# A change to a kernel

A Trainium2 kernel in Tile for eight cores. Each change is traced through the code before it is run; then its result is given, and at the end why.

## The inputs

From the reference program:

~~~python
D_MODEL = 1024
BATCH = 1
SEQ = 512
DEPTH = 1
HEAD_DIM = 64
GDN_HEADS = 6
GDN_CONV = 4
GDN_CHUNK = 64
GDN_WIDTH = GDN_HEADS * HEAD_DIM
NSA_HEADS = 6
NSA_KV_HEADS = 2
NSA_GROUP = NSA_HEADS // NSA_KV_HEADS
NSA_WIDTH = NSA_HEADS * HEAD_DIM
NSA_KV_WIDTH = NSA_KV_HEADS * HEAD_DIM
CMP_LEN = 32
CMP_STRIDE = 16
CMP_HIDDEN = 256
SEL_BLOCK = 64
SEL_TOPK = 16
WINDOW = 512
Q_BLOCK = 128
FORCED_SCORE = 1e4
POOL_WINDOWS = (2, 4, 8, 16)
POOL_GROUP_DIM = 64
POOL_WIDTH = 4 * POOL_GROUP_DIM
D_MIX = GDN_WIDTH + NSA_WIDTH + POOL_WIDTH
IN_SPLITS = (3 * GDN_WIDTH, GDN_WIDTH, GDN_HEADS, GDN_HEADS, NSA_WIDTH, 6 * NSA_KV_WIDTH, 3 * NSA_HEADS, POOL_WIDTH)
D_IN = 3 * GDN_WIDTH + GDN_WIDTH + GDN_HEADS + GDN_HEADS + NSA_WIDTH + 6 * NSA_KV_WIDTH + 3 * NSA_HEADS + POOL_WIDTH
D_FF = 4 * D_MODEL
EPS = 1e-6
kernel_name = "hymba_gdn_nsa_pool_hybrid"
~~~

The reference program's inputs, by name, type and shape, before any split over the cores:

~~~text
x: bfloat16 [1, 512, 1024]
norm_mix: bfloat16 [1, 1024]
w_in: bfloat16 [1, 1024, 2974]
conv_w: bfloat16 [1, 4, 1152]
a_log: bfloat16 [1, 6]
dt_bias: bfloat16 [1, 6]
gdn_norm: bfloat16 [1, 64]
nsa_q_norm: bfloat16 [1, 64]
nsa_k_norm: bfloat16 [1, 3, 64]
cmp_pos: bfloat16 [1, 2, 32, 64]
cmp_w1: bfloat16 [1, 2, 2048, 256]
cmp_w2: bfloat16 [1, 2, 256, 64]
pool_w: bfloat16 [1, 4, 64, 64]
pool_scale: bfloat16 [1, 256]
w_out: bfloat16 [1, 1024, 1024]
norm_ffn: bfloat16 [1, 1024]
w_ffn1: bfloat16 [1, 1024, 4096]
w_ffn2: bfloat16 [1, 4096, 1024]
~~~

## The kernel

This version passes the check below. Parts that the changes do not touch are left out, as marked.

~~~python
import numpy as np
import ml_dtypes
from concourse import mybir
import concourse.bass as bass
AX = ("core_a", "core_b", "hbm")
RG = [list(range(8))]
BF = mybir.dt.bfloat16
F16 = mybir.dt.float16
F32 = mybir.dt.float32
AF = mybir.ActivationFunctionType
OP = mybir.AluOpType
AL = mybir.AxisListType
NEG = -1.0e30
NTAB = 576 + 264
NCT = 128 + 384 + 64 + 64 + 128 + 64 + 64 + 64 + 128 + 128
def input_shard_spec():
    return {"w_ffn1": (None, None, AX), "w_ffn2": (None, AX, None)}
def _tables():
    p = np.arange(128)
    b = ml_dtypes.bfloat16
    i64 = np.arange(64)
    s, c = i64[:, None], i64[None, :]
# ... lines 23 to 28 left out
    def put(m):
        nonlocal o
        ct[0:m.shape[0], o:o + m.shape[1]] = m
        o += m.shape[1]
# ... lines 33 to 35 left out
        for hf in range(2):
# ... lines 37 to 53 left out
        pc = np.zeros((128, 132), np.float32)
# ... lines 55 to 71 left out
def kernel(tc, ins, outs):
    nc = tc.nc
    V, S, G, T = nc.vector, nc.scalar, nc.gpsimd, nc.tensor
# ... lines 75 to 82 left out
    with contextlib.ExitStack() as st:
# ... lines 84 to 88 left out
        pd = st.enter_context(tc.psum_pool(name="pd", bufs=1))
        def PA(shape, dt=F32, nm="a"):
            return pa.tile(shape, dt, name=nm, tag="a")
        def PB(shape, dt=F32, nm="b"):
            return pb.tile(shape, dt, name=nm, tag="b")
        def PC(shape, dt=F32, nm="c"):
            return pc_.tile(shape, dt, name=nm, tag="c")
        def PD(shape, dt=F32, nm="d"):
            return pd.tile(shape, dt, name=nm, tag="d")
        def act(o, i, f, **k):
            return S.activation(out=o, in_=i, func=f, **k)
        E = mybir.EngineType
        st.enter_context(tc.block(schedule_with_timeline_sim=True))
        st.enter_context(tc.manual_schedule(engines={E.SP}))
        scr = sb.tile([128, 256], BF, name="scr")
        V.memset(scr[:], 0.0)
        def warm(rhs, n):
            wz = PD([128, 512], F32, "wz")
            for i in range(n):
                T.matmul(wz[:, 0:rhs.shape[-1]], lhsT=scr[:, 0:128], rhs=rhs, start=True, stop=True)
        S.preload_act_table_set("natural_log_exp_and_others")
        xin = sb.tile([128, 4, 1024], BF, name="xin", tag="TG1")
        xr = ins["x"].rearrange("o (t p) d -> p (o t) d", p=128)
        cb = sb.tile([128, 128], BF, name="cb")
        nrow = sb.tile([8, 128], BF, name="nrow")
        crow = sb.tile([36, 128], BF, name="crow")
# ... lines 115 to 120 left out
        ident = cb[:, 0:128]
        win = ins["w_in"]
        wt = sb.tile([128, 3, 8, 128], BF, name="wt", tag="TG7")
# ... lines 124 to 141 left out
        vrow = sb.tile([32, 128], BF, name="vrow")
# ... lines 143 to 149 left out
        ab = sb.tile([64, 2, 6], BF, name="ab")
        sp.dma_start(out=ab[:, 0, :], in_=ins["a_log"][0:1, :].to_broadcast([64, 6]))
        sp.dma_start(out=ab[:, 1, :], in_=ins["dt_bias"][0:1, :].to_broadcast([64, 6]))
        ct = sb.tile([128, NCT], BF, name="ct")
        sp.dma_start(out=ct[:], in_=ct_d[:, :])
        tab = sb.tile([128, NTAB], BF, name="tab")
        sp.dma_start(out=tab[:], in_=tab_d[bass.ds(pid, 1)].rearrange("o p c -> (o p) c"))
        mk = tab[:, 0:576]
        pc = tab[:, 576:840].bitcast(F32)
# ... lines 159 to 167 left out
        bones = ct[:, 1088:1216]
        prow = sb.tile([64, 128], BF, name="prow")
        sp.dma_start(out=prow[:].rearrange("p (a d) -> p a d", a=2),
                     in_=ins["cmp_pos"].rearrange("o k i d -> (o k i) d").unsqueeze(1).to_broadcast([64, 2, 64]))
        w2t = sb.tile([128, 2, 2, 64], BF, name="w2t")
        xo = sb.tile([64, 1024], BF, name="xo")
        xoT = sb.tile([128, 8, 64], BF, name="xoT")
        pw = sb.tile([128, 2, 128], BF, name="pw")
        G.memset(pw[:], 0.0)
        def load_wo(i):
            sp.dma_start(out=wo[:, 2 * i:2 * i + 2], in_=ins["w_out"][0, 256 * i:256 * i + 256].rearrange("(k p) d -> p k d", p=128))
        def load_small():
            sp.dma_start(out=w2t[:].rearrange("p c k d -> p (c k) d"), in_=ins["cmp_w2"][0].rearrange("c (k p) d -> p (c k) d", p=128))
            sp.dma_start(out=xo[:], in_=ins["x"][0, bass.ds(pid * 64, 64), :])
            for hf in range(2):
                sp.dma_start(out=pw[64 * hf:64 * hf + 64, :, 64 * hf:64 * hf + 64],
                             in_=ins["pool_w"][0, hf:4:2].rearrange("g c d -> c g d"))
        w1t = sb.tile([128, 2, 16, 256], BF, name="w1t", tag="TG4")
        wo = sb.tile([128, 8, 1024], BF, name="wo", tag="TG5")
        def load_w1(c, j):
            sp.dma_start(out=w1t[64 * j:64 * j + 64, c],
                         in_=ins["cmp_w1"][0, c, 1024 * j:1024 * j + 1024].rearrange("(i d) h -> d i h", d=64))
        load_w1(0, 0)
        eps = sb.tile([128, 1], F32, name="eps")
        V.memset(eps[:], 1e-6)
        sAs = [sb.tile([128, 8, 67], BF, name=f"sA{t}") for t in range(2)]
        for t in range(2):
            V.memset(sAs[t][:, 0, 0:3], 0.0)
        kcn = sb.tile([128, 32], BF, name="kcn")
        V.memset(kcn[:], 0.0)
        pv = V.partition_id()
        def rstd_small(o, ss, n, p=128):
            t_ = wk.tile([128, 16], F32, name="rs_t")
            w_ = o.shape[-1]
            act(t_[0:p, 0:w_], ss, AF.Ln, scale=1.0 / n, bias=eps[0:p, :])
            act(o, t_[0:p, 0:w_], AF.Exp, scale=-0.5)
        def sigm(o, i, p, shape, nm, e=None):
            act(o, i, AF.Exp, scale=-1.0)
            (e or V).tensor_scalar(out=o, in0=o, scalar1=1e18, scalar2=None, op0=OP.min)
            act(o, o, AF.Ln, bias=1.0)
            act(o, o, AF.Exp, scale=-1.0)
        front = tc.manual_schedule(engines={E.PE, E.Activation, E.DVE, E.Pool})
        front.__enter__()
        ss = sb.tile([128, 4], F32, name="ss")
        rs = sb.tile([128, 4], F32, name="rs")
        hT = sb.tile([128, 8, 512], BF, name="hT", tag="TG2")
        ncol = sb.tile([128, 8], BF, name="ncol")
        ncf = sb.tile([128, 8], F32, name="ncf")
        vcol = sb.tile([128, 32], F32, name="vcol")
        hps = {}
        def sq_act(t):
            jk = wk.tile([128, 1024], BF, name="jk")
            act(jk[:], xin[:, t, :], AF.Square, accum_out=ss[:, t:t + 1])
        def sq_dve(t):
            jk = wk.tile([128, 1024], BF, name="jk")
            V.scalar_tensor_tensor(out=jk[:], in0=xin[:, t, :], scalar=1.0, in1=xin[:, t, :],
                                   op0=OP.mult, op1=OP.mult, accum_out=ss[:, t:t + 1])
        def tr_(t):
            hps[t] = PA([128, 8, 128], BF, "hps")
            for k in range(8):
                T.transpose(hps[t][:, k, :], xin[:, t, 128 * k:128 * k + 128], ident)
        def hcp(t, e, k0=0, k1=8):
            e(out=hT[:, k0:k1, 128 * t:128 * t + 128], in_=hps[t][:, k0:k1, :])
        def wscale(e, t, k0, k1):
            e.tensor_tensor(out=wt[:, t, k0:k1, :], in0=wt[:, t, k0:k1, :],
                            in1=ncol[:, k0:k1].unsqueeze(2).to_broadcast([128, k1 - k0, 128]), op=OP.mult)
        def inproj(ps, t, ks=range(8), c0=0, c1=512, first=0, last=7):
            pv_ = ps[:].rearrange("p a b -> p (a b)") if len(ps.shape) == 3 else ps[:]
            for k in ks:
                T.matmul(pv_[:, c0:c1], lhsT=wt[:, t, k, :], rhs=hT[:, k, c0:c1], start=(k == first), stop=(k == last))
        dg = sb.tile([128, 9, 4, 128], BF, name="dg", tag="TG3")
        def diag(e, i0, i1):
            if e is S:
                for i in range(i0, i1):
                    for k in range(4):
                        act(dg[:, i, k, :], ident, AF.Copy, scale=ccol[:, 9 * k + i:9 * k + i + 1])
            else:
                n = i1 - i0
                e.tensor_tensor(out=dg[:, i0:i1], in0=ident.unsqueeze(1).unsqueeze(1).to_broadcast([128, n, 4, 128]),
                                in1=ccb[:].rearrange("p (k i) -> p i k", k=4)[:, i0:i1, :].unsqueeze(3).to_broadcast([128, n, 4, 128]),
                                op=OP.mult)
        def sacopy(t, ip):
            V.tensor_tensor(out=sAs[t][:, :, 3:67], in0=ip[:], in1=rsb[:].rearrange("p (a b) -> p a b", b=64), op=OP.mult)
            V.tensor_copy(out=sAs[t][:, 1:8, 0:3], in_=sAs[t][:, 0:7, 64:67])
        ccol = sb.tile([128, 36], F32, name="ccol")
        ccb = sb.tile([128, 36], BF, name="ccb")
        rhl = sb.tile([128, 2, 4], BF, name="rhl")
        rsb = sb.tile([128, 512], F32, name="rsb")
# ... lines 256 to 262 left out
        V.tensor_copy(out=ncol[:], in_=nps[:])
        cps = PB([128, 36], BF, "ccps")
        T.transpose(cps[:], crow[:], ident[0:36, 0:36])
        V.tensor_copy(out=ccb[:], in_=cps[:])
        hcp(1, V.tensor_copy)
        V.tensor_copy(out=ccol[:], in_=ccb[:])
        V.tensor_copy(out=ncf[:], in_=ncol[:])
# ... lines 270 to 278 left out
        psg = PC([128, 512], F32, "ipg")
        def rs_bcast(t0, t1):
            rstd_small(rs[:, t0:t1], ss[:, t0:t1], 1024)
            V.tensor_copy(out=rhl[:, 0, t0:t1], in_=rs[:, t0:t1])
            V.tensor_tensor(out=rhl[:, 1, t0:t1], in0=rs[:, t0:t1], in1=rhl[:, 0, t0:t1], op=OP.subtract)
        def rs_mm(t0, t1):
            for t in range(t0, t1):
                for i in range(2):
                    T.matmul(rbp[:, 128 * t:128 * t + 128], lhsT=rhl[:, i, t:t + 1].to_broadcast([128, 128]), rhs=ident,
                             start=(i == 0), stop=(i == 1))
            S.copy(out=rsb[:, 128 * t0:128 * t1], in_=rbp[:, 128 * t0:128 * t1])
# ... lines 290 to 305 left out
        A = [sb.tile([128, 8, 67], BF, name=f"A{t}") for t in range(2)]
        with tc.collective(replica_groups=RG, shared_outs=[a[:] for a in A], sems=2) as cc:
            i0 = cc.remote_dma_broadcast_einops(A[0][:], sAs[0][:], remote_sem=cc.sems[0], rearrange="R p S f -> S p R f")
            inproj(ip1, 1)
            T.transpose(vps[:], vrow[:], ident[0:32, 0:32])
            diag(G, 6, 7)
            diag(V, 5, 6)
            for k in range(8):
                act(wt[:, 2, k, :], wt[:, 2, k, :], AF.Copy, scale=ncf[:, k:k + 1])
            sacopy(1, ip1)
            i1 = cc.remote_dma_broadcast_einops(A[1][:], sAs[1][:], remote_sem=cc.sems[1], rearrange="R p S f -> S p R f")
            V.tensor_copy(out=vcol[:], in_=vps[:])
            diag(G, 7, 8)
            diag(G, 8, 9)
            inproj(psg, 2, range(4))
            cc.wait_inc(cc.sems[0], i0, acquire=[A[0][:]])
            cc.wait_inc(cc.sems[1], i1, acquire=[A[1][:]])
        kvs = sb.tile([128, 512], F32, name="kvs")
        al = sb.tile([64, 6], F32, name="al")
        act(al[:], ab[:, 0, :], AF.Exp)
        gqk = sb.tile([128, 3], F32, name="gqk")
        V.tensor_scalar(out=gqk[:], in0=vcol[:, 20:23], scalar1=vcol[:, 19:20], scalar2=0.125, op0=OP.mult, op1=OP.mult)
        front.__exit__(None, None, None)
        gpid = G.partition_id()
        gt = sb.tile([1, 4], BF, name="gt")
        sp.dma_start(out=gt[:, 0:1], in_=A[0][0:1, 0, 0:1])
        load_w1(0, 1), load_w1(1, 0), load_w1(1, 1)
        load_small(), load_wo(0)
        ksq = sb.tile([128, 512], BF, name="ksq")
        S8 = sb.tile([128, 8, 3, 64], BF, name="S8", tag="TG7")
        V.memset(S8[:, 0], 0.0)
        def bch(ap):
            return ap.unsqueeze(2).to_broadcast([ap.shape[0], ap.shape[1], 64])
        def bcm(ap, n=3):
            return ap.unsqueeze(1).to_broadcast([ap.shape[0], n, 64])
        def half(hf):
            return slice(64 * hf, 64 * hf + 64)
        qkv = sb.tile([128, 9, 64], BF, name="qkv")
        def conv(lo, hi, pool):
            cp = pool([128, hi - lo, 64], F32, "cp")
            for i in range(lo, hi):
                a_ = A[0][:, i] if i < 6 else A[0][:, 7] if i == 6 else A[1][:, i - 7]
                for k in range(4):
                    T.matmul(cp[:, i - lo, :], lhsT=dg[:, i, k, :], rhs=a_[:, k:k + 64], start=(k == 0), stop=(k == 3))
            return cp
        sgs = {}
        def silu_(i, cp, step):
            if step == 0:
                sgs[i] = sb.tile([128, 3, 64], F32, name=f"sg{i}")
            sg = sgs[i]
            if step == 0:
                act(sg[:], cp[:], AF.Exp, scale=-1.0)
                V.tensor_scalar(out=sg[:], in0=sg[:], scalar1=1e18, scalar2=None, op0=OP.min)
            elif step == 1:
                act(sg[:], sg[:], AF.Ln, bias=1.0)
                act(sg[:], sg[:], AF.Exp, scale=-1.0)
            else:
                V.tensor_tensor(out=qkv[:, 3 * i:3 * i + 3, :], in0=cp[:], in1=sg[:], op=OP.mult)
        kh = sb.tile([128, 3, 64], F16, name="kh")
        qh = sb.tile([128, 3, 64], F16, name="qh")
        nps_ = {}
        def l2n_(i, o, pool, step):
            x_ = qkv[:, 3 * i:3 * i + 3, :]
            if step == 0:
                sq_ = sb.tile([128, 3, 64], BF, name=f"sq{i}")
                V.tensor_tensor(out=sq_[:], in0=x_, in1=x_, op=OP.mult)
                nps_[i] = pool([128, 3, 64], F32, "np")
                T.matmul(nps_[i][:], lhsT=bones, rhs=sq_[:], start=True, stop=True)
            elif step == 1:
                nr_ = sb.tile([128, 3, 64], F32, name=f"nr{i}")
                act(nr_[:], nps_[i][:], AF.Ln, bias=eps[:])
                act(nr_[:], nr_[:], AF.Exp, scale=-0.5)
                nps_[i] = nr_
            else:
                V.tensor_tensor(out=o[:], in0=x_, in1=nps_[i][:], op=OP.mult)
        def rowsum(gp, mask, beta):
            if mask is not None:
                T.matmul(gp[:], lhsT=i2, rhs=bcm(mask), start=True, stop=False)
            for h in range(6):
                o = gp[half(h % 2), h // 2, :]
                T.matmul(o, lhsT=hl[:, 0, h:h + 1].to_broadcast([128, 64]), rhs=tri, start=(mask is None), stop=(mask is None) or (not beta and h >= 4))
                if beta:
                    T.matmul(o, lhsT=hl[:, 1, h:h + 1].to_broadcast([128, 64]), rhs=ist, start=False, stop=(h >= 4))
        def blockdiag(e, j, nm, src):
            o = sb.tile([128, 3, 2, 64], F16, name=nm)
            e.tensor_tensor(out=o[:], in0=src.unsqueeze(2).to_broadcast([128, 3, 2, 64]),
                            in1=mbd[:, j].unsqueeze(1).to_broadcast([128, 3, 2, 64]), op=OP.mult)
            return o[:].rearrange("p q a b -> p q (a b)")
        sm_ = {}
        rhs = sb.tile([128, 3, 128], F16, name="rhs")
        kd = sb.tile([128, 3, 64], F16, name="kd")
        kvt = {}
        def htr(o, i, idn):
            for j in range(3):
                for hf in range(2):
                    T.transpose(o[half(hf), j, :], i[half(hf), j, :], idn[half(hf), half(hf)])
        def kv_ev(i):
            o = (rhs[:, :, 0:64], rhs[:, :, 64:128], kd[:])[i]
            V.tensor_tensor(out=o, in0=kvt[0 if i != 0 else 1][:], in1=bch(sm_[("beta", "begx", "kds")[i]]), op=OP.mult)
        nqf = A[1][:, 5:8, 3:67]
        nsq = sb.tile([128, 3, 64], BF, name="nsq")
        qn = sb.tile([128, 3, 4, 64], BF, name="qn")
        nr = sb.tile([128, 3, 64], F32, name="nr")
        zf = A[1][:, 2:5, 3:67]
        zs = sb.tile([128, 3, 64], BF, name="zs")
        zt = sb.tile([128, 3, 64], F32, name="zt")
        zr = sb.tile([128, 3, 64], F32, name="zr")
        def z_(step):
            if step == 0:
                act(zr[:], zf, AF.Exp, scale=-1.0)
                V.tensor_scalar(out=zr[:], in0=zr[:], scalar1=1e18, scalar2=None, op0=OP.min)
            elif step == 1:
                act(zr[:], zr[:], AF.Ln, bias=1.0)
                act(zr[:], zr[:], AF.Exp, scale=-1.0)
                V.scalar_tensor_tensor(out=zs[:], in0=zf, scalar=vcol[:, 18:19], in1=zr[:], op0=OP.mult, op1=OP.mult)
            else:
                ztp = PA([128, 3, 64], BF, "ztp")
                htr(ztp, zs, ident)
                S.copy(out=zt[:], in_=ztp[:])
        gate = sb.tile([64, 6, 3], F32, name="gate")
        gg = sb.tile([128, 2, 5], F32, name="gg")
        def gates():
            ge = sb.tile([64, 18], F32, name="ge")
            act(ge[:], bg[:, 64:82], AF.Exp, scale=-1.0)
            V.tensor_scalar(out=ge[:], in0=ge[:], scalar1=1.0, scalar2=1e30, op0=OP.add, op1=OP.min)
            V.reciprocal(out=gate[:].rearrange("p a b -> p (a b)"), in_=ge[:])
            for hf in range(2):
                G.tensor_copy(out=gg[half(hf), :, 0:2], in_=gate[:, hf:6:3, 1:3])
                G.tensor_copy(out=gg[half(hf), :, 2], in_=gate[:, 2:6:3, 1 + hf])
                G.tensor_copy(out=gg[half(hf), :, 3], in_=gate[:, hf:6:3, 0])
                G.tensor_copy(out=gg[half(hf), :, 4], in_=gate[:, 2:6:3, 0])
        def q_scale(br):
            if br == 1:
                G.tensor_tensor(out=nr[:], in0=nr[:], in1=nqf, op=OP.mult)
            G.tensor_scalar(out=qn[:, br, 0:3], in0=nr[:], scalar1=gqk[:, br:br + 1], scalar2=1.0, op0=OP.mult, op1=OP.mult)
            if br == 0:
                G.tensor_copy(out=qn[:, 0, 3, :], in_=qn[:, 0, 2, :])
        VA = sb.tile([128, 2, 4, 2, 64], BF, name="VA")
        def v_tr(br):
            vp = PB([128, 4, 128], BF, "vp")
            for kt in range(4):
                T.transpose(vp[:, kt, :], B8[:, 3 + 2 * br, 128 * kt:128 * kt + 128], ident)
            (V.tensor_copy if br else S.copy)(out=VA[:, br], in_=vp[:].rearrange("p k (g d) -> p k g d", d=64))
        qkT = sb.tile([128, 3, 64], F16, name="qkT")
        GT = sb.tile([128, 3, 64], F16, name="GT")
        qd0 = sb.tile([128, 3, 64], F32, name="qd0")
        egr = sb.tile([128, 3, 64], F32, name="egr")
        def qk_a():
            gp0 = PA([128, 3, 64], F32, "gp0")
            rowsum(gp0, cm[:, 0, :], False)
            egp = PA([128, 3, 64], F32, "egp")
            rowsum(egp, None, False)
            df0 = wk.tile([128, 3, 64], F32, name="df")
            V.tensor_tensor(out=df0[:], in0=gp0[:], in1=bch(gs[:, 0, :]), op=OP.subtract)
            act(egr[:], egp[:], AF.Exp)
            act(DT[:, 0], df0[:], AF.Exp)
        def qk_b():
            kp = PA([128, 3, 64], F32, "kpq")
            for q in range(3):
                for hf in range(2):
                    T.matmul(kp[half(hf), q, :], lhsT=kh[half(hf), q, :], rhs=qh[half(hf), q, :], start=True, stop=True)
            V.scalar_tensor_tensor(out=qkT[:], in0=kp[:], scalar=0.125, in1=DT[:, 0], op0=OP.mult, op1=OP.mult)
            V.scalar_tensor_tensor(out=qd0[:], in0=qh[:], scalar=0.125, in1=egr[:], op0=OP.mult, op1=OP.mult)
        def qk_c():
            gp_ = PA([128, 3, 64], F32, "gtp")
            for q in range(3):
                for hf in range(2):
                    T.matmul(gp_[half(hf), q, :], lhsT=w[half(hf), q, :], rhs=qkT[half(hf), q, :], start=True, stop=True)
            V.tensor_tensor(out=GT[:], in0=qd0[:], in1=gp_[:], op=OP.subtract)
        yT = sb.tile([128, 8, 64], BF, name="yT")
        def pool_0():
            uw = sb.tile([128, 2, 80], F32, name="uw", tag="TG14")
            B8f = B8[:].rearrange("p r f -> p (r f)")
            for t in range(2):
                V.tensor_copy(out=uw[:, t, :], in_=B8f[:, bass.ds(pv * 64 + (6 + t) * 512 - 16, 80)])
            V.tensor_scalar(out=uw[:, :, 0:16], in0=uw[:, :, 0:16], scalar1=pc[:, 129:130], scalar2=None, op0=OP.mult)
            sws.append(uw)
        sws = []
        def pool_1(i0, i1):
            for i, sh in list(enumerate((1, 2, 4, 8)))[i0:i1]:
                prev = sws[-1]
                n_ = sb.tile([128, 2, 80], F32, name=f"sw{i}")
                lo = 2 * sh - 1
                G.tensor_tensor(out=n_[:, :, lo:80], in0=prev[:, :, lo:80], in1=prev[:, :, lo - sh:80 - sh], op=OP.add)
                sws.append(n_)
        def pool_2():
            uw, sw = sws[0], sws[1:]
            mn = sb.tile([128, 2, 64], F32, name="mn")
            for gi in range(4):
                P_ = slice(64 * (gi % 2), 64 * (gi % 2) + 64)
                G.tensor_tensor(out=mn[P_, gi // 2, :], in0=sw[gi][P_, gi // 2, 16:80],
                                in1=pc[P_, 64 * (gi // 2):64 * (gi // 2) + 64], op=OP.mult)
            mu = sb.tile([128, 2, 64], BF, name="mu")
            G.tensor_tensor(out=mu[:], in0=mn[:], in1=uw[:, :, 16:80], op=OP.subtract)
            sm_["mu"] = mu
        def pool_b():
            mu = sm_["mu"]
            pop = PA([128, 2, 64], F32, "pop")
            for t in range(2):
                T.matmul(pop[:, t, :], lhsT=pw[:, t, :], rhs=mu[:, t, :], start=True, stop=True)
            for t in range(2):
                V.tensor_scalar(out=yT[:, 6 + t, :], in0=pop[:, t, :], scalar1=vcol[:, 16 + t:17 + t], scalar2=None, op0=OP.mult)
        kc2 = sb.tile([128, 2, 2, 512], BF, name="kc2", tag="TG6")
        hp = []
        hb = sb.tile([128, 2, 2], F32, name="hb")
        hx = sb.tile([128, 2, 2, 62], F32, name="hx")
        hr = sb.tile([128, 2, 2, 62], F32, name="hr")
        hid = sb.tile([128, 2, 2, 62], BF, name="hid")
        Vm = sb.tile([128, 4, 64], BF, name="Vm")
        G.memset(Vm[:], 0.0)
        pcs = sb.tile([128, 2, 2, 32], F32, name="pcs")
        pce = sb.tile([128, 4, 32], BF, name="pce")
        pcm = sb.tile([128, 4, 32], BF, name="pcm")
        pcT = sb.tile([128, 128], BF, name="pcT")
        def c_pos():
            pp = PD([128, 64], BF, "pp")
            T.transpose(pp[:], prow[:], ident[0:64, 0:64])
            for j in range(2):
                for g in range(2):
                    V.tensor_copy(out=kc2[64 * j:64 * j + 64, :, g, 496:512],
                                  in_=pp[64 * j:64 * j + 64, :].rearrange("p (c j i) -> p c j i", c=2, j=2)[:, :, j, :])
        def c_kc():
            for g in range(2):
                for j in range(2):
                    G.tensor_copy(out=kc2[64 * j:64 * j + 64, :, g, 0:496], in_=B8[64 * g:64 * g + 64, 0:2, 16 * j:16 * j + 496])
        def c_hp(c, hh_):
            if not hp:
                hpt = PD([128, 2, 2, 64], F32, "hp")
                hp.extend(hpt[:, i] for i in range(2))
            for i0 in range(16):
                T.matmul(hp[c][:, hh_, :], lhsT=w1t[:, c, i0, 128 * hh_:128 * hh_ + 128],
                         rhs=kc2[:, c, :, :].rearrange("p g (b i) -> p g b i", i=16)[:, :, :, i0],
                         start=(i0 == 0), stop=(i0 == 15))
        def c_silu(c, step):
            hpv = hp[c]
            if step == 0:
                V.tensor_copy(out=hb[:, c], in_=hpv[:, :, 63])
                V.tensor_tensor(out=hx[:, c].rearrange("p c (g b) -> p c g b", g=2), in0=hpv.rearrange("p b (g t) -> p b g t", g=2)[:, :, :, 0:31],
                                in1=hb[:, c].unsqueeze(2).unsqueeze(3).to_broadcast([128, 2, 2, 31]), op=OP.add)
            elif step == 1:
                act(hr[:, c], hx[:, c], AF.Exp, scale=-1.0)
                V.tensor_scalar(out=hr[:, c], in0=hr[:, c], scalar1=1e18, scalar2=None, op0=OP.min)
            elif step == 2:
                act(hr[:, c], hr[:, c], AF.Ln, bias=1.0)
                act(hr[:, c], hr[:, c], AF.Exp, scale=-1.0)
            else:
                V.tensor_tensor(out=hid[:, c], in0=hx[:, c], in1=hr[:, c], op=OP.mult)
        ckt = {}
        def c_k(step):
            if step == 0:
# ... lines 556 to 560 left out
                ckt["q"] = sb.tile([128, 31], BF, name="ksq2")
                act(ckt["q"][:], kcp[:], AF.Square)
            elif step == 1:
                kssp = PA([128, 31], F32, "kssp")
                T.matmul(kssp[:], lhsT=bones, rhs=ckt["q"][:], start=True, stop=True)
                kcl = ckt["l"] = sb.tile([128, 31], F32, name="kcl")
# ... lines 567 to 570 left out
        def c_v():
            vcp = PA([128, 64], F32, "vcp")
            for b_ in range(4):
                g = b_ // 2
                for hh_ in range(2):
                    T.matmul(vcp[32 * b_:32 * b_ + 31, :], lhsT=hid[:, 1, hh_, 31 * g:31 * g + 31], rhs=w2t[:, 1, hh_, :],
                             start=(hh_ == 0), stop=(hh_ == 1))
            for b_ in range(4):
                V.tensor_copy(out=Vm[32 * b_:32 * b_ + 31, b_, :], in_=vcp[32 * b_:32 * b_ + 31, :])
        def c_score():
            for g in range(2):
                gs = slice(64 * g, 64 * g + 64)
                scp = PC([128, 2, 32], F32, "scp")
                T.matmul(scp[:], lhsT=ident, rhs=mk[:, 512:544].unsqueeze(1).to_broadcast([128, 2, 32]), start=True, stop=False)
                T.matmul(scp[:, 0, :], lhsT=qn[gs, 0, 0:2, :], rhs=kcn[gs, :], start=False, stop=False)
                T.matmul(scp[:, 1, :], lhsT=qn[gs, 0, 2:4, :], rhs=kcn[gs, :], start=False, stop=True)
                mx = wk.tile([128, 2], F32, name="mx")
                V.tensor_reduce(out=mx[:], in_=scp[:], axis=AL.X, op=OP.max)
                V.tensor_tensor(out=pcs[:, g], in0=scp[:], in1=mx[:].unsqueeze(2).to_broadcast([128, 2, 32]), op=OP.subtract)
        def c_prob():
            act(pce[:], pcs[:].rearrange("p a b c -> p (a b) c"), AF.Exp)
            V.tensor_tensor(out=pcm[:], in0=pce[:], in1=mk[:, 544:576].unsqueeze(1).to_broadcast([128, 4, 32]), op=OP.mult)
            cs = sb.tile([128, 4], F32, name="cs")
            V.tensor_reduce(out=cs[:], in_=pcm[:], axis=AL.X, op=OP.add)
            V.tensor_scalar(out=cs[:], in0=cs[:], scalar1=1e-30, scalar2=None, op0=OP.max)
            V.reciprocal(out=cs[:], in_=cs[:])
            V.tensor_tensor(out=cs[:].rearrange("p (g j) -> p g j", g=2), in0=cs[:].rearrange("p (g j) -> p g j", g=2), in1=gg[:, :, 3:5], op=OP.mult)
            V.tensor_tensor(out=pcm[:], in0=pcm[:], in1=cs[:].unsqueeze(2).to_broadcast([128, 4, 32]), op=OP.mult)
        yns = []
        def yn():
            if not yns:
                yns.append(PD([128, 3, 64], F32, "yn"))
                T.matmul(yns[0][:], lhsT=scr[:, 0:128], rhs=scr[:, 0:192], start=True, stop=False)
            return yns[0]
        def c_av():
            pctp = PC([128, 128], BF, "pctp")
            T.transpose(pctp[:], pcm[:].rearrange("p a b -> p (a b)"), ident)
            S.copy(out=pcT[:], in_=pctp[:])
            for h in range(6):
                g, t = h // 3, h % 3
                T.matmul(yn()[half(h % 2), h // 2, :], lhsT=Vm[:, 2 * g + t // 2, :], rhs=pcT[:, half(t % 2)], start=False, stop=(h >= 4))
        mkA = mk[:, 0:512]
        PTs, ut = {}, {}
        sct = [(g, ti) for g in range(2) for ti in range(3)]
        def sc_mm(i):
            g, ti = sct[i]
            gs_ = half(g)
            ut[i] = sp_ = PC([128, 512], F32, "sc")
            if ti < 2:
                T.matmul(sp_[:], lhsT=qn[gs_, 1 + ti, 0:2, :], rhs=B8[gs_, 2 + 2 * ti, :], start=True, stop=False)
            else:
                for br in range(2):
                    T.matmul(sp_[half(br), :], lhsT=qn[gs_, 1 + br, 2, :], rhs=B8[gs_, 2 + 2 * br, :], start=True, stop=False)
            T.matmul(sp_[:], lhsT=ident, rhs=mkA, start=False, stop=True)
        def sc_max(i):
            nm = sb.tile([128, 2], F32, name=f"nm{i}")
            V.tensor_reduce(out=nm[:, 0:1], in_=ut[i][:], axis=AL.X, op=OP.max, negate=True)
            ut[i] = ut[i], nm
        def sc_exp(i):
            sp_, nm = ut[i]
            pe = wk.tile([128, 512], BF, name="pe", tag="pe", bufs=3)
            act(pe[:], sp_[:], AF.Exp, bias=nm[:, 0:1], accum_out=nm[:, 1:2])
            ut[i] = pe, nm
        def sc_scale(i):
            g, ti = sct[i]
            pe, nm = ut[i]
            V.reciprocal(out=nm[:, 1:2], in_=nm[:, 1:2])
            V.tensor_scalar(out=pe[:], in0=pe[:], scalar1=nm[:, 1:2], scalar2=gg[:, g, ti:ti + 1], op0=OP.mult, op1=OP.mult)
        def sc_tr(i, e):
            pe, nm = ut[i]
            ptp = PB([128, 4, 128], BF, "ptp")
            for kt in range(4):
                T.transpose(ptp[:, kt, :], pe[:, 128 * kt:128 * kt + 128], ident)
            PT = sb.tile([128, 4, 128], BF, name=f"PT{i}")
            e(out=PT[:], in_=ptp[:])
            PTs[sct[i]] = PT
        def attend(i):
            g, ti = sct[i]
            for j in range(2):
                t, br = (j, ti) if ti < 2 else (2, j)
                h = 3 * g + t
                for kt in range(4):
                    T.matmul(yn()[half(h % 2), h // 2, :], lhsT=VA[:, br, kt, g, :], rhs=PTs[g, ti][:, kt, half(j)],
                             start=False, stop=False)
        man = tc.manual_schedule(engines={E.PE, E.Activation, E.DVE, E.Pool})
        man.__enter__()
        hpc = tc.high_priority()
        hpc.__enter__()
        bgp = PB([64, 128], BF, "bgp")
        T.transpose(bgp[:], A[0][:, 6, 3:67], ident)
        ck = conv(3, 6, PA)
        G.tensor_tensor(out=nsq[:], in0=nqf, in1=nqf, op=OP.mult)
        inproj(psg, 2, range(4, 8))
        bg = sb.tile([64, 128], F32, name="bg")
        V.tensor_copy(out=bg[:], in_=bgp[:])
        t2 = sb.tile([64, 2, 6], F32, name="t2")
        V.tensor_scalar(out=t2[:, 0, :], in0=bg[:, 0:6], scalar1=-1.0, scalar2=None, op0=OP.mult)
        V.tensor_tensor(out=t2[:, 1, :], in0=bg[:, 6:12], in1=ab[:, 1, :], op=OP.add)
        t2n = sb.tile([64, 2, 6], F32, name="t2n")
        V.scalar_tensor_tensor(out=t2n[:], in0=t2[:], scalar=-1.0, in1=t2[:], op0=OP.mult, op1=OP.min)
        silu_(1, ck, 0)
        t2e = sb.tile([64, 2, 6], F32, name="t2e")
        act(t2e[:], t2n[:], AF.Exp)
        t2l = sb.tile([64, 2, 6], F32, name="t2l")
        act(t2l[:], t2e[:], AF.Ln, bias=1.0)
        silu_(1, ck, 1)
        gates()
        V.tensor_tensor(out=kvs[:], in0=psg[:], in1=rsb[:], op=OP.mult)
        spl = sb.tile([64, 2, 6], F32, name="spl")
        V.scalar_tensor_tensor(out=spl[:], in0=t2[:], scalar=0.0, in1=t2l[:], op0=OP.max, op1=OP.add)
        gb = sb.tile([64, 2, 6], F32, name="gb")
        V.scalar_tensor_tensor(out=gb[:, 0, :], in0=spl[:, 1, :], scalar=-1.0, in1=al[:], op0=OP.mult, op1=OP.mult)
        V.tensor_scalar(out=gb[:, 1, :], in0=spl[:, 0, :], scalar1=-1.0, scalar2=None, op0=OP.mult)
        hl = sb.tile([128, 2, 6], BF, name="hl")
        V.tensor_copy(out=hl[0:64], in_=gb[:])
        silu_(1, ck, 2)
        V.tensor_tensor(out=hl[64:128], in0=gb[:], in1=hl[0:64], op=OP.subtract)
        act(ksq[:], kvs[:], AF.Square)
        diag(G, 0, 1), diag(G, 1, 2), diag(G, 2, 3)
        warm(scr[:], 3)
        l2n_(1, kh, PA, 0)
        gsp = PB([128, 3, 3], F32, "gsp")
        for hf in range(2):
            for j, (l, k) in enumerate(((tri, 0), (on16, 0), (ist, 1))):
                T.matmul(gsp[half(hf), j, :], lhsT=l, rhs=hl[:, k, hf:6:2], start=True, stop=True)
        gp1 = PB([128, 3, 64], F32, "gp1")
        rowsum(gp1, cm[:, 1, :], True)
        l2n_(1, kh, PA, 1)
        pss = PC([128, 512], F32, "kss")
        T.matmul(pss[:], lhsT=bones, rhs=ksq[:], start=True, stop=True)
        c_pos()
        gs = sb.tile([128, 3, 3], F32, name="gs")
        V.tensor_copy(out=gs[:], in_=gsp[:])
        df = wk.tile([128, 3, 64], F32, name="df")
        V.tensor_tensor(out=df[:], in0=gp1[:], in1=bch(gs[:, 0, :]), op=OP.subtract)
        l2n_(1, kh, PA, 2)
        DT = sb.tile([128, 2, 3, 64], F32, name="DT", tag="TG8")
        act(DT[:, 1], df[:], AF.Exp)
        kp = PA([128, 3, 64], F32, "kp")
        for q in range(3):
            for hf in range(2):
                T.matmul(kp[half(hf), q, :], lhsT=kh[half(hf), q, :], rhs=kh[half(hf), q, :], start=True, stop=True)
        DTb = sb.tile([128, 3, 2, 64], F32, name="DTb", tag="TG9")
        V.tensor_tensor(out=DTb[:], in0=DT[:, 1].unsqueeze(2).to_broadcast([128, 3, 2, 64]),
                        in1=mbd[:, 0].unsqueeze(1).to_broadcast([128, 3, 2, 64]), op=OP.mult)
        kl = sb.tile([128, 512], F32, name="kl", tag="TG13")
        kr = sb.tile([128, 512], F32, name="kr", tag="TG14")
        sB = sb.tile([128, 512], BF, name="sB")
        act(kl[:], pss[:], AF.Ln, scale=1.0 / 64, bias=eps[:])
        act(kr[:], kl[:], AF.Exp, scale=pc[:, 128:129])
        def full(nm):
            return sb.tile([128, 3, 128], F16, name=nm)
        Ub = full("Ub")
        V.tensor_tensor(out=Ub[:].rearrange("p q (a b) -> p q a b", a=2), in0=kp[:].unsqueeze(2).to_broadcast([128, 3, 2, 64]),
                        in1=DTb[:], op=OP.mult)
        U = sb.tile([128, 3, 64], F16, name="U")
        V.tensor_tensor(out=U[:], in0=kp[:], in1=DT[:, 1], op=OP.mult)
        Um = blockdiag(G, 1, "Um", U[:])
        tp = PA([128, 3, 128], F16, "tp")
        for q in range(3):
            T.transpose(tp[:, q, :], Ub[:, q, :], id16)
        kvt[0] = PB([128, 3, 64], F16, "ktp")
        htr(kvt[0], kh, id16)
        Lb = full("Lb")
        S.copy(out=Lb[:], in_=tp[:])
        idb = id16.unsqueeze(1).to_broadcast([128, 3, 128])
        us = sb.tile([128, 3, 64], F16, name="Us")
        V.tensor_tensor(out=us[:], in0=U[:], in1=bcm(m16), op=OP.mult)
        Y = sb.tile([128, 3, 64], F16, name="Y0")
        V.tensor_tensor(out=Y[:], in0=bcm(is16), in1=us[:], op=OP.subtract)
        dec = sb.tile([128, 4, 3], F32, name="dec")
        V.tensor_tensor(out=dec[:, 0], in0=gs[:, 1], in1=gs[:, 0], op=OP.subtract)
        V.tensor_tensor(out=dec[:, 1], in0=gs[:, 0], in1=gs[:, 2], op=OP.add)
        V.tensor_copy(out=dec[:, 2:4], in_=gs[:, 1:3])
        act(dec[:], dec[:], AF.Exp)
        for j, nm in enumerate(("kds", "begx", "gl", "beta")):
            sm_[nm] = dec[:, j]
        X = full("X0")
        V.tensor_tensor(out=X[:], in0=idb, in1=Lb[:], op=OP.subtract)
        V.tensor_tensor(out=sB[:], in0=kvs[:], in1=kr[:], op=OP.mult)
        def square(lev):
            nonlocal lc, uc
            pl = PA([128, 3, 128], F32, "pl")
            for q in range(3):
                T.matmul(pl[:, q, :], lhsT=uc[:, q, :], rhs=lc[:, q, :], start=True, stop=True)
            pu = PA([128, 3, 128], F32, "pu")
            for q in range(3):
                T.matmul(pu[:, q, :], lhsT=lc[:, q, :], rhs=uc[:, q, :], start=True, stop=True)
            lc, uc = full(f"l2_{lev}"), full(f"u2_{lev}")
            pw_.append((lc, uc))
            S.copy(out=lc[:], in_=pl[:])
            V.tensor_copy(out=uc[:], in_=pu[:])
        yxp, pw_ = {}, []
        def yx_mm(lev):
            lc, uc = pw_[lev]
            yxp["x"] = px = PB([128, 3, 128], F32, "px")
            T.matmul(px[:], lhsT=id16, rhs=X[:], start=True, stop=False)
            for q in range(3):
                T.matmul(px[:, q, :], lhsT=uc[:, q, :], rhs=X[:, q, :], start=False, stop=(q == 2))
            yxp["y"] = py = PB([128, 3, 64], F32, "py")
            T.matmul(py[:], lhsT=id16, rhs=Y[:], start=True, stop=False)
            for q in range(3):
                T.matmul(py[:, q, :], lhsT=lc[:, q, :], rhs=Y[:, q, :], start=False, stop=(q == 2))
        def yx_ev(lev):
            nonlocal X, Y
            X, Y = full(f"X{lev}"), sb.tile([128, 3, 64], F16, name=f"Y{lev}")
            S.copy(out=X[:], in_=yxp["x"][:])
            V.tensor_copy(out=Y[:], in_=yxp["y"][:])
        B8 = sb.tile([128, 8, 512], BF, name="B8", tag="TG17")
        with tc.collective(replica_groups=RG, shared_outs=[B8[:]], sems=1) as cc:
            inc = cc.remote_dma_broadcast_einops(B8[:], sB[:], remote_sem=cc.sems[0], repeat="R p f -> S p R f")
            nsp = PC([128, 3, 64], F32, "nsp")
            T.matmul(nsp[:], lhsT=bones, rhs=nsq[:], start=True, stop=True)
            lc, uc = Lb, Ub
            square(0)
            cv = conv(6, 9, PD)
            kv_ev(1)
            act(nr[:], nsp[:], AF.Ln, scale=1.0 / 64, bias=eps[:])
            act(nr[:], nr[:], AF.Exp, scale=-0.5)
            q_scale(1), q_scale(2), q_scale(0)
            glI = sb.tile([128, 3, 64], F32, name="glI", tag="TG12")
            G.tensor_tensor(out=glI[:], in0=bcm(is16), in1=bch(sm_["gl"]), op=OP.mult)
            G.tensor_copy(out=xoT[:], in_=hT[:, :, bass.ds(gpid * 64, 64)])
            cc.wait_inc(cc.sems[0], inc, acquire=[B8[:]])
        square(1)
        yx_mm(0)
# ... lines 797 to 799 left out
        yx_mm(1)
        silu_(2, cv, 0)
        yx_ev(2)
        c_kc()
        yx_mm(2)
        yx_ev(3)
        silu_(2, cv, 1)
        Yb = blockdiag(V, 2, "Yb", Y[:])
        pn = PA([128, 3, 128], F32, "pn")
# ... lines 809 to 813 left out
        Nn, Mn = full("Nn"), full("Mn")
        S.copy(out=Nn[:], in_=pn[:])
        V.tensor_copy(out=Mn[:], in_=pm[:])
        silu_(2, cv, 2)
# ... lines 818 to 825 left out
        Z = full("Z")
        V.tensor_tensor(out=Z[:], in0=Yb, in1=pz[:], op=OP.subtract)
        N2 = full("N2")
        S.copy(out=N2[:], in_=p2[:])
        kv_ev(0)
        YF = full("YF")
        pf = [PA([128, 2 - i, 128], F32, "pf") for i in range(2)]
        T.matmul(pf[0][:], lhsT=id16, rhs=Z[:, 0:2], start=True, stop=False)
        T.matmul(pf[1][:], lhsT=id16, rhs=Z[:, 2:3], start=True, stop=False)
        for q in range(3):
            T.matmul(pf[q // 2][:, q % 2, :], lhsT=N2[:, q, :], rhs=Z[:, q, :], start=False, stop=(q > 0))
        S.copy(out=YF[:, 0:2], in_=pf[0][:])
        V.tensor_copy(out=YF[:, 2:3], in_=pf[1][:])
        u = sb.tile([128, 3, 64], BF, name="u")
        w = sb.tile([128, 3, 64], F16, name="w")
        sE = sb.tile([128, 2, 3, 64], BF, name="sE")
# ... lines 842 to 847 left out
        V.tensor_copy(out=w[:], in_=wp[:])
        S.copy(out=u[:], in_=up[:])
        mp = [PA([128, 3, 64], F32, "mp") for j in range(2)]
        for j in range(2):
            for q in range(3):
                for hf in range(2):
                    l, r = (w, kd) if j == 0 else (kd, u)
                    T.matmul(mp[j][half(hf), q, :], lhsT=l[half(hf), q, :], rhs=r[half(hf), q, :], start=True, stop=True)
        V.tensor_tensor(out=sE[:, 0].bitcast(F16), in0=glI[:], in1=mp[0][:], op=OP.subtract)
        S.copy(out=sE[:, 1], in_=mp[1][:])
        hpc.__exit__(None, None, None)
        man.__exit__(None, None, None)
        f1 = sb.tile([128, 8, 512], BF, name="f1", tag="TG1")
        f2 = sb.tile([128, 4, 1024], BF, name="f2", tag="TG2")
        def load_f1(i):
            sp.dma_start(out=f1[:, 4 * i:4 * i + 4], in_=ins["w_ffn1"][0, 512 * i:512 * i + 512].rearrange("(k p) d -> p k d", p=128))
        sp.dma_start(out=gt[:, 1:2], in_=B8[0:1, 0, 0:1])
        load_wo(1), load_wo(2), load_wo(3)
        E8 = sb.tile([128, 8, 2, 3, 64], BF, name="E8", tag="TG16")
        with tc.collective(replica_groups=RG, shared_outs=[E8[:]], sems=1) as cc:
            inc = cc.remote_dma_broadcast_einops(E8[:], sE[:], remote_sem=cc.sems[0], repeat="R p a h f -> S p R a h f")
            V2, S2 = V.tensor_copy, S.copy
            sc_mm(0)
            sc_max(0)
            v_tr(0)
            v_tr(1)
            sc_exp(0)
            sc_mm(1)
            sc_max(1)
            c_hp(0, 0)
# ... lines 878 to 890 left out
            sc_mm(3)
            silu_(0, cq, 0)
            sc_tr(1, V2)
            c_hp(1, 0), c_hp(1, 1)
            c_silu(0, 1)
            sc_max(3)
            silu_(0, cq, 1)
            c_silu(0, 2)
            pool_b()
            cc.wait_inc(cc.sems[0], inc, acquire=[E8[:]])
        sp.dma_start(out=gt[:, 2:3], in_=E8[0:1, 0, 0, 0, 0:1])
        load_f1(0), load_f1(1)
        for i in range(2):
            sp.dma_start(out=f2[:, 2 * i:2 * i + 2], in_=ins["w_ffn2"][0, 256 * i:256 * i + 256].rearrange("(k p) d -> p k d", p=128))
        def scan(j, e):
            sp2 = PA([128, 3, 64], F32, "sp2")
            T.matmul(sp2[:], lhsT=ident, rhs=E8[:, j, 1], start=True, stop=(j == 0))
            if j > 0:
                for h in range(6):
                    T.matmul(sp2[half(h % 2), h // 2, :], lhsT=E8[half(h % 2), j, 0, h // 2, :].bitcast(F16),
                             rhs=S8[half(h % 2), j, h // 2, :], start=False, stop=(h >= 4))
            e(out=S8[:, j + 1], in_=sp2[:])
        with tc.high_priority():
            scan(0, S2)
        silu_(0, cq, 2)
        l2n_(0, qh, PA, 0)
        sc_scale(2)
        sc_exp(3)
        c_silu(0, 3)
        c_silu(1, 0)
        with tc.high_priority():
            scan(1, S2)
        l2n_(0, qh, PA, 1)
        sc_tr(2, V2)
        c_k(0)
# ... lines 926 to 957 left out
        Sc = sb.tile([128, 3, 64], BF, name="Sc")
        S8f = S8[:].rearrange("p r h f -> p (r h f)")
        V.tensor_copy(out=Sc[:].rearrange("p h f -> p (h f)"), in_=S8f[:, bass.ds(pv * 192, 192)])
# ... lines 961 to 966 left out
        osq = sb.tile([128, 3, 64], F32, name="osq", tag="TG10")
        act(osq[:], op_[:], AF.Square)
        on = sb.tile([128, 3, 64], F32, name="on", tag="TG11")
        V.tensor_tensor(out=on[:], in0=op_[:], in1=zt[:], op=OP.mult)
        sc_tr(4, S2)
        sc_scale(5)
        oss = sb.tile([128, 3], F32, name="oss")
        V.tensor_reduce(out=oss[:], in_=osq[:], axis=AL.X, op=OP.add)
        ors = sb.tile([128, 3], F32, name="ors")
# ... lines 976 to 979 left out
        yg = sb.tile([128, 3, 64], BF, name="yg")
        V.tensor_tensor(out=yg[:], in0=on[:], in1=bch(ors[:]), op=OP.mult)
        yp_ = PB([128, 3, 64], BF, "ytp")
        htr(yp_, yg, ident)
        S.copy(out=yT[:, 0:3, :], in_=yp_[:])
        attend(4), attend(5)
        c_av()
        S.copy(out=yT[:, 3:6, :], in_=yn()[:])
# ... lines 988 to 996 left out
        H8 = [sb.tile([128, 8, 4, 64], BF, name=f"H8{n}", tag=("TG3", "TG8")[n]) for n in range(2)]
        sH = [sb.tile([128, 4, 64], BF, name=f"sH{n}") for n in range(2)]
# ... lines 999 to 1005 left out
        x2 = sb.tile([64, 1024], F32, name="x2")
# ... lines 1007 to 1010 left out
        s2 = sb.tile([64, 2], F32, name="s2")
        for n in range(2):
            ns = slice(512 * n, 512 * n + 512)
            V.tensor_tensor(out=x2[:, ns], in0=wps[n][:], in1=xo[:, ns], op=OP.add)
            jk2 = wk.tile([64, 512], F32, name="jk2", tag="jk")
            act(jk2[:], x2[:, ns], AF.Square, accum_out=s2[:, n:n + 1])
        s2t = sb.tile([64, 1], F32, name="s2t")
        V.tensor_tensor(out=s2t[:], in0=s2[:, 0:1], in1=s2[:, 1:2], op=OP.add)
        r2l = sb.tile([64, 1], F32, name="r2l")
        act(r2l[:], s2t[:], AF.Ln, scale=1.0 / 1024, bias=eps[0:64, :])
        r2 = sb.tile([64, 1], F32, name="r2")
        act(r2[:], r2l[:], AF.Exp, scale=-1.0)
        aT = sb.tile([128, 4, 512], BF, name="aT", tag="TG6")
# ... lines 1024 to 1029 left out
        for m in range(4):
            fp = fps[m]
            rl = wk.tile([128, 512], BF, name="rl")
# ... lines 1033 to 1035 left out
        parts = [sb.tile([64, 8, cw], BF, name=f"part{n}", tag=("TG4", "TG7", "TG3")[n]) for n, (c0, cw) in enumerate(pieces)]
        recv = [sb.tile([64, 8, cw], BF, name=f"recv{n}", tag=("TG16", "TG17", "TG1")[n]) for n, (c0, cw) in enumerate(pieces)]
        O8 = sb.tile([64, 8, 1024], BF, name="O8", tag="TG5")
        with tc.collective(replica_groups=RG, shared_outs=[r[:] for r in recv] + [O8[:]], sems=6) as cc:
# ... lines 1040 to 1049 left out
            for n, (c0, cw) in enumerate(pieces):
# ... lines 1051 to 1055 left out
                fin = sb.tile([64, cw], BF, name=f"fin{n}")
# ... lines 1057 to 1064 left out
~~~

## The check

Each version is built for the chip and then run in the instruction-level simulator with its race detector on. The run must end, and the outputs must be finite and agree with the reference within bounds. A version can fail by a data race, a semaphore race, a deadlock, NaN or inf, wrong values, a read of memory that it has not written, or a refusal by the build. The simulator fills memory that was never written with NaN and refuses most reads of bytes that still belong to an earlier tile. Tile gives a tile its slot at its first write; tiles of one tag take their slots in the order in which the code first writes them, while other ready work may be reordered; a deadlock over slots is found when the kernel is built.

## Change 1, to the kernel above

~~~diff
--- before.py
+++ after.py
@@ -333,7 +333,6 @@
         load_small(), load_wo(0)
         ksq = sb.tile([128, 512], BF, name="ksq")
         S8 = sb.tile([128, 8, 3, 64], BF, name="S8", tag="TG7")
-        V.memset(S8[:, 0], 0.0)
         def bch(ap):
             return ap.unsqueeze(2).to_broadcast([ap.shape[0], ap.shape[1], 64])
         def bcm(ap, n=3):
@@ -616,12 +615,13 @@
             g, ti = sct[i]
             gs_ = half(g)
             ut[i] = sp_ = PC([128, 512], F32, "sc")
-            if ti < 2:
-                T.matmul(sp_[:], lhsT=qn[gs_, 1 + ti, 0:2, :], rhs=B8[gs_, 2 + 2 * ti, :], start=True, stop=False)
-            else:
-                for br in range(2):
-                    T.matmul(sp_[half(br), :], lhsT=qn[gs_, 1 + br, 2, :], rhs=B8[gs_, 2 + 2 * br, :], start=True, stop=False)
-            T.matmul(sp_[:], lhsT=ident, rhs=mkA, start=False, stop=True)
+            for c in (slice(0, 256), slice(256, 512)):
+                if ti < 2:
+                    T.matmul(sp_[:, c], lhsT=qn[gs_, 1 + ti, 0:2, :], rhs=B8[gs_, 2 + 2 * ti, c], start=True, stop=False)
+                else:
+                    for br in range(2):
+                        T.matmul(sp_[half(br), c], lhsT=qn[gs_, 1 + br, 2, :], rhs=B8[gs_, 2 + 2 * br, c], start=True, stop=False)
+                T.matmul(sp_[:, c], lhsT=ident, rhs=mkA[:, c], start=False, stop=True)
         def sc_max(i):
             nm = sb.tile([128, 2], F32, name=f"nm{i}")
             V.tensor_reduce(out=nm[:, 0:1], in_=ut[i][:], axis=AL.X, op=OP.max, negate=True)
@@ -674,8 +674,6 @@
         t2l = sb.tile([64, 2, 6], F32, name="t2l")
         act(t2l[:], t2e[:], AF.Ln, bias=1.0)
         silu_(1, ck, 1)
-        gates()
-        V.tensor_tensor(out=kvs[:], in0=psg[:], in1=rsb[:], op=OP.mult)
         spl = sb.tile([64, 2, 6], F32, name="spl")
         V.scalar_tensor_tensor(out=spl[:], in0=t2[:], scalar=0.0, in1=t2l[:], op0=OP.max, op1=OP.add)
         gb = sb.tile([64, 2, 6], F32, name="gb")
@@ -683,33 +681,31 @@
         V.tensor_scalar(out=gb[:, 1, :], in0=spl[:, 0, :], scalar1=-1.0, scalar2=None, op0=OP.mult)
         hl = sb.tile([128, 2, 6], BF, name="hl")
         V.tensor_copy(out=hl[0:64], in_=gb[:])
-        silu_(1, ck, 2)
         V.tensor_tensor(out=hl[64:128], in0=gb[:], in1=hl[0:64], op=OP.subtract)
-        act(ksq[:], kvs[:], AF.Square)
-        diag(G, 0, 1), diag(G, 1, 2), diag(G, 2, 3)
-        warm(scr[:], 3)
-        l2n_(1, kh, PA, 0)
         gsp = PB([128, 3, 3], F32, "gsp")
         for hf in range(2):
             for j, (l, k) in enumerate(((tri, 0), (on16, 0), (ist, 1))):
                 T.matmul(gsp[half(hf), j, :], lhsT=l, rhs=hl[:, k, hf:6:2], start=True, stop=True)
         gp1 = PB([128, 3, 64], F32, "gp1")
         rowsum(gp1, cm[:, 1, :], True)
+        silu_(1, ck, 2)
+        l2n_(1, kh, PA, 0)
+        V.tensor_tensor(out=kvs[:], in0=psg[:], in1=rsb[:], op=OP.mult)
         l2n_(1, kh, PA, 1)
-        pss = PC([128, 512], F32, "kss")
-        T.matmul(pss[:], lhsT=bones, rhs=ksq[:], start=True, stop=True)
-        c_pos()
         gs = sb.tile([128, 3, 3], F32, name="gs")
         V.tensor_copy(out=gs[:], in_=gsp[:])
         df = wk.tile([128, 3, 64], F32, name="df")
         V.tensor_tensor(out=df[:], in0=gp1[:], in1=bch(gs[:, 0, :]), op=OP.subtract)
-        l2n_(1, kh, PA, 2)
         DT = sb.tile([128, 2, 3, 64], F32, name="DT", tag="TG8")
         act(DT[:, 1], df[:], AF.Exp)
+        l2n_(1, kh, PA, 2)
         kp = PA([128, 3, 64], F32, "kp")
         for q in range(3):
             for hf in range(2):
                 T.matmul(kp[half(hf), q, :], lhsT=kh[half(hf), q, :], rhs=kh[half(hf), q, :], start=True, stop=True)
+        act(ksq[:], kvs[:], AF.Square)
+        pss = PC([128, 512], F32, "kss")
+        T.matmul(pss[:], lhsT=bones, rhs=ksq[:], start=True, stop=True)
         DTb = sb.tile([128, 3, 2, 64], F32, name="DTb", tag="TG9")
         V.tensor_tensor(out=DTb[:], in0=DT[:, 1].unsqueeze(2).to_broadcast([128, 3, 2, 64]),
                         in1=mbd[:, 0].unsqueeze(1).to_broadcast([128, 3, 2, 64]), op=OP.mult)
@@ -717,7 +713,6 @@
         kr = sb.tile([128, 512], F32, name="kr", tag="TG14")
         sB = sb.tile([128, 512], BF, name="sB")
         act(kl[:], pss[:], AF.Ln, scale=1.0 / 64, bias=eps[:])
-        act(kr[:], kl[:], AF.Exp, scale=pc[:, 128:129])
         def full(nm):
             return sb.tile([128, 3, 128], F16, name=nm)
         Ub = full("Ub")
@@ -733,6 +728,7 @@
         htr(kvt[0], kh, id16)
         Lb = full("Lb")
         S.copy(out=Lb[:], in_=tp[:])
+        act(kr[:], kl[:], AF.Exp, scale=pc[:, 128:129])
         idb = id16.unsqueeze(1).to_broadcast([128, 3, 128])
         us = sb.tile([128, 3, 64], F16, name="Us")
         V.tensor_tensor(out=us[:], in0=U[:], in1=bcm(m16), op=OP.mult)
@@ -787,7 +783,11 @@
             kv_ev(1)
             act(nr[:], nsp[:], AF.Ln, scale=1.0 / 64, bias=eps[:])
             act(nr[:], nr[:], AF.Exp, scale=-0.5)
+            gates()
+            diag(G, 0, 1), diag(G, 1, 2), diag(G, 2, 3)
+            c_pos()
             q_scale(1), q_scale(2), q_scale(0)
+            G.memset(S8[:, 0], 0.0)
             glI = sb.tile([128, 3, 64], F32, name="glI", tag="TG12")
             G.tensor_tensor(out=glI[:], in0=bcm(is16), in1=bch(sm_["gl"]), op=OP.mult)
             G.tensor_copy(out=xoT[:], in_=hT[:, :, bass.ds(gpid * 64, 64)])
@@ -852,9 +852,9 @@
             for q in range(3):
                 for hf in range(2):
                     l, r = (w, kd) if j == 0 else (kd, u)
-                    T.matmul(mp[j][half(hf), q, :], lhsT=l[half(hf), q, :], rhs=r[half(hf), q, :], start=True, stop=True)
-        V.tensor_tensor(out=sE[:, 0].bitcast(F16), in0=glI[:], in1=mp[0][:], op=OP.subtract)
-        S.copy(out=sE[:, 1], in_=mp[1][:])
+                    e2 = T.matmul(mp[j][half(hf), q, :], lhsT=l[half(hf), q, :], rhs=r[half(hf), q, :], start=True, stop=True)
+        e0 = V.tensor_tensor(out=sE[:, 0].bitcast(F16), in0=glI[:], in1=mp[0][:], op=OP.subtract)
+        e1 = S.copy(out=sE[:, 1], in_=mp[1][:])
         hpc.__exit__(None, None, None)
         man.__exit__(None, None, None)
         f1 = sb.tile([128, 8, 512], BF, name="f1", tag="TG1")
@@ -871,6 +871,9 @@
             sc_max(0)
             v_tr(0)
             v_tr(1)
+            later = contextlib.ExitStack()
+            for e_ in (e0, e1, e2):
+                later.enter_context(tc.issue_after(e_.ins))
             sc_exp(0)
             sc_mm(1)
             sc_max(1)
@@ -897,6 +900,7 @@
             silu_(0, cq, 1)
             c_silu(0, 2)
             pool_b()
+            later.close()
             cc.wait_inc(cc.sems[0], inc, acquire=[E8[:]])
         sp.dma_start(out=gt[:, 2:3], in_=E8[0:1, 0, 0, 0, 0:1])
         load_f1(0), load_f1(1)
~~~

### Trace

1. Diff in order.
 - `V.memset(S8[:, 0], 0.0)` leaves DVE. S8 has tag TG7, shared with `wt`.
 - `sc_mm` splits its 512 columns into two runs of 256 in one PC bank.
 - `gates()`, the `kvs` product, `silu_(1, ck, 2)`, the `ksq` square, `diag(G, 0..3)`, `warm`, `l2n_(1, ...)`, `pss` and `c_pos()` move or go. They touch PB, PA, PC, PD, `kc2` and `dg`.
 - The `kr` exponential moves below the `Lb` copy.
 - Inside the B8 collective, after `q_scale`'s input `nr`, come `gates()`, `diag` on Pool, `c_pos()` and `G.memset(S8[:, 0], 0.0)`.
 - `e0`, `e1`, `e2` name the last sE instructions, and `tc.issue_after` hangs the E8 block's instructions behind them.

2. S8. Who writes `S8[:, 0]` before its first read? `scan(1)` reads `S8[..., 1]`, and the first dynamic read of all slices is the `Sc` copy, much later. `G.memset` precedes both in the code, and Tile tracks the dependency. The slot TG7 held `wt`, whose last printed reader is `inproj(psg, 2, range(4, 8))`, early in `man`. Pool's memset comes after that and nothing there waits on Pool's later work. It closes.

3. `sc_mm`. Can the second `start=True` spoil the first half? For i=0 (g=0, ti=0) the order on PE is: QK into columns 0..255 with start, the mask added there, QK into 256..511 with start, the mask added there. The Trainium skill's PSUM page says that a starting matmul clears the written-bits of the whole 2 KiB bank on the quadrants it writes, and leaves data alone. By the second start, columns 0..255 already hold QK plus mask and receive nothing more, so cleared bits do no harm. The second run sets bits for 256..511 and the mask accumulates there.
 For i=2 and i=5 (ti=2), `half(0)` covers quadrants 0 and 1, `half(1)` quadrants 2 and 3; each start clears its own two, and the mask over 128 partitions follows both. Shapes: `B8[gs_, r, c]` is 64 by 256, `mkA[:, c]` is 128 by 256, the output 256 columns. It closes, with the reduce over all 512 columns after the last matmul.

4. The `kvs` chain. `psg` is a PC tile read by `kvs`; the next PC tile is `kss`, written on PE after `kp`. On DVE `kvs` comes before the `gs` copy, with nothing ahead of it that needs `kss`. ACT does `ksq` after `DT`, then `kl` after `pss`. `kr` now follows `Lb` on ACT; `sB` on DVE comes after `X`, and reads `kr`. `X` needs `Lb`, which precedes `kr`. No circle.

5. `l2n_` and `ck`. `gsp` and `gp1` need `hl`, and `hl` no longer has `silu_(1, ck, 2)` between its halves. `ck` stays in PA until that product, now after `rowsum`; no PA tile is first written between. Step 0 of `l2n_` then writes `np` in PA. On DVE the order is product, square, `kvs`; PE's `np` matmul waits for the square only. `l2n_(1, kh, PA, 2)` precedes `kp`, which reads `kh`. It closes.

6. `gates()` and `diag`. `gate` and `gg` are read first by `sc_scale` and `c_prob`, later. `diag(G, 0..3)` fills `dg[:, 0:3]`, needed by the conv that makes `cq`; its lines are left out, but `silu_(0, cq, 0)` lies in the E8 block. All the Pool operands are in SBUF. It closes.

7. `c_pos()`. It makes `pp = PD([128, 64], BF, "pp")`. PD is `tc.psum_pool(name="pd", bufs=1)`, every tile tagged "d": one slot. Which tile holds that slot at the new place? The lines above it in the same block say `cv = conv(6, 9, PD)`. So `cv` is written on PE first, and `pp` is next in tag order.
 When is `cv` released? Its readers are in `silu_(2, cv, ...)`: step 0 reads `cp` in `act(sg[:], cp[:], AF.Exp, scale=-1.0)`, step 2 reads it again in `V.tensor_tensor(out=qkv[:, 6:9, :], in0=cp[:], in1=sg[:], op=OP.mult)`. Step 0 stands after `yx_mm(1)`, step 2 after the `Mn` copy: both below `c_pos()`.

8. Is there a way round by reordering? The block stands inside `man = tc.manual_schedule(engines={E.PE, E.Activation, E.DVE, E.Pool})`, so those four engines keep the written order. By hand on the queues:
 - PE: conv into `cv`; then `T.transpose(pp[:], prow[:], ...)` needs the PD slot, thus `cv`'s release.
 - DVE: `kv_ev(1)`, the `ge` operations, then the four `V.tensor_copy(out=kc2[..., 496:512], in_=pp[...])` need that transpose; only after them come `square(1)`'s copy and, later, `silu_(2, cv, 2)`.
 - Release of `cv` needs `silu_(2, cv, 2)`.
 So transpose waits for product, product stands behind the copies on DVE, copies wait for the transpose. The circle has no exit. On PE `square(1)` is stuck behind the transpose as well.

9. Was the old place free of it? There `c_pos()` stood ahead of `conv(6, 9, PD)`: `pp` was read by the four DVE copies, then the slot passed to `cv`. The move reversed the two tiles in the only slot.

10. `issue_after`. `later` opens after `v_tr(1)` and closes before `wait_inc`. The edges point from later instructions to `e0`, `e1`, `e2`, all written earlier on DVE, ACT and PE; none of those three waits on the E8 block. `contextlib` is already in use by the kernel. No circle here.

11. Weighing. The remaining moves close on the printed lines. The PD circle of steps 7 and 8 does not depend on timing or on any left-out line: one slot, `cv` live until `silu_(2, cv, 2)`, `pp` demanded before it on engines held to the written order. The forecast is a slot deadlock, most likely found when the kernel is built, ahead of any numeric check.

Verdict before the run: it deadlocks (chance of passing: 3 in 100).

### Result

The version deadlocked.

~~~text
concourse.bass_interp.DeadlockException: Deadlock detected!
Tile pp_584 (needed by I-585, InstMatmult from kernel.py::521) is waiting for a slot of tag 'd' of pool 'pd' (bufs=1); all of that tag's slots are held by cp_553.
If the tiles on a line above must be live at the same time, raise bufs= for their tag or give some of them another tag.
Core 0, ins I-586, InstTensorCopy from kernel.py::524 deadlocked waiting for instruction I-585, InstMatmult from kernel.py::521 to complete in instruction I-586
Core 0, ins I-587, InstTensorCopy from kernel.py::524 deadlocked waiting for instruction I-585, InstMatmult from kernel.py::521 to complete in instruction I-587
Core 0, ins I-587, InstTensorCopy from kernel.py::524 deadlocked waiting for instruction I-586, InstTensorCopy from kernel.py::524 to start in instruction I-587
Core 0, ins I-588, InstTensorCopy from kernel.py::524 deadlocked waiting for instruction I-587, InstTensorCopy from kernel.py::524 to start in instruction I-588
Core 0, ins I-601, InstMatmult from kernel.py::751 deadlocked waiting for instruction I-585, InstMatmult from kernel.py::521 to start in instruction I-601
Core 0, ins I-602, InstMatmult from kernel.py::751 deadlocked waiting for instruction I-601, InstMatmult from kernel.py::751 to start in instruction I-602
Core 0, ins I-603, InstMatmult from kernel.py::751 deadlocked waiting for instruction I-602, InstMatmult from /op
~~~

## Why change 1 failed

Another version passed the same check. Against the failing version:

~~~diff
--- before.py
+++ after.py
@@ -517,7 +517,7 @@
         pcm = sb.tile([128, 4, 32], BF, name="pcm")
         pcT = sb.tile([128, 128], BF, name="pcT")
         def c_pos():
-            pp = PD([128, 64], BF, "pp")
+            pp = PC([128, 64], BF, "pp")
             T.transpose(pp[:], prow[:], ident[0:64, 0:64])
             for j in range(2):
                 for g in range(2):
~~~

The rule comes from the code and the message. `pd` is `tc.psum_pool(name="pd", bufs=1)` and `PD` gives every tile tag "d", so one tile holds the slot until its last reader is done.

Change 1 moves `c_pos()` below `cv = conv(6, 9, PD)`. That conv names its tile "cp"; it is the `cp_553` of the message. Its last reader is the multiply in `silu_(2, cv, 2)`, on DVE, after the `Mn` copy. `pp = PD([128, 64], BF, "pp")` now asks for the slot before that.

`tc.manual_schedule` holds PE and DVE to the written order. The transpose I-585 waits for the slot. The 2 × 2 = 4 copies into `kc2`, I-586 among them, wait for I-585. The multiply that would free `cp_553` stands behind those copies on DVE. On PE the matmul I-601, likely the first of `square(1)`, waits for I-585 to start.

In the kernel before the change `c_pos()` stood above the conv, so `pp` was read out before `cv` took the slot.

The repair's one line, `pp = PC(...)`, cures it. In PC the earlier tiles `kss` and `nsp` have their last readers, the `kl` and `nr` Ln activations, written above `c_pos()`, so nothing waits on later work.

On a chip. The build stops while the instructions are being ordered, so no program exists and nothing reaches a chip.

The trace in hindsight. Steps 7 and 8 decided it, tracing one slot, `cv` live until `silu_(2, cv, 2)`, and fixed queue order; the message names the same holder and waiter.

Two false steps, beside the cause. Step 1 says that the calls it lists touch PB; none of them reads or writes a PB tile, since `gsp` and `gp1` are not among them. Step 6: "`gate` and `gg` are read first by `sc_scale` and `c_prob`". That holds for `gg` only; the printed readers of `gate` are the `G.tensor_copy` lines inside `gates()` itself, 4 × 2 = 8 copies.

Step 11's "most likely" is settled: the build stopped. The passing version keeps the other moves, so the `sc_mm` split, the `S8` memset and `issue_after` pass the simulator's check. Step 6 rested on left-out lines for the conv that makes `cq`.

To carry over. When a call that allocates from a one-slot pool is moved within a manually scheduled region, list that tag's tiles in their new order and check that the last reader of each is written before the next tile's first write.
